# A change to a kernel

A Trainium2 kernel in raw Bass. Each change is traced through the code before it is run; then its result is given, and at the end why.

## The inputs

From the reference program:

~~~python
D_MODEL = 1024
BATCH = 1
SEQ = 256
DEPTH = 1
DEC_BATCH = 1
DEC_SEQ = 512
PAST_LEN = 128
N_META = 16
EPS = 1e-6
D_FF = 2816
SSD_D_INNER = D_MODEL
SSD_HEADDIM = 64
SSD_HEADS = SSD_D_INNER // SSD_HEADDIM
SSD_GROUPS = 4
SSD_STATE = 128
SSD_CONV = 5
SSD_CHUNK = 128
SSD_GN = SSD_GROUPS * SSD_STATE
SSD_CONV_DIM = SSD_D_INNER + 2 * SSD_GN
HG_WIDTH = D_MODEL
HG_HEADDIM = 128
HG_HEADS = HG_WIDTH // HG_HEADDIM
HG_CHUNK = 64
IN_WIDTHS = (SSD_D_INNER, SSD_CONV_DIM, 2 * SSD_HEADS, HG_WIDTH, 2 * HG_WIDTH, HG_WIDTH, HG_WIDTH, 2 * D_MODEL)
IN_COLS = sum(IN_WIDTHS)
kernel_name = 'hybrid_ssd_hgrn2_bidir_encoder'
_drawn_inputs = setup_inputs
def setup_inputs(seed: int = 0) -> dict:
    key = jax.random.key(seed)
    ks = jax.random.split(key, 26)
    nrm = lambda k, shape, scale: jax.random.normal(k, shape, jnp.float32) * scale
    gain = lambda k, shape: 1.0 + 0.05 * jax.random.normal(k, shape, jnp.float32)
    dt0 = jnp.exp(jax.random.uniform(ks[0], (DEPTH, 2, SSD_HEADS), jnp.float32, np.log(1e-3), np.log(1e-1)))
    return {
        'x_prompt': nrm(ks[1], (BATCH, SEQ, D_MODEL), 1.0),
        'x_sample': nrm(ks[2], (DEC_BATCH, DEC_SEQ, D_MODEL), 1.0),
        'meta_tokens': nrm(ks[3], (N_META, D_MODEL), 1.0),
        'ffn1_norm': gain(ks[4], (DEPTH, D_MODEL)),
        'ffn1_w_gate_up': nrm(ks[5], (DEPTH, D_MODEL, 2 * D_FF), D_MODEL ** -0.5),
        'ffn1_w_down': nrm(ks[6], (DEPTH, D_FF, D_MODEL), D_FF ** -0.5),
        'mix_norm': gain(ks[7], (DEPTH, D_MODEL)),
        'w_in': nrm(ks[8], (DEPTH, D_MODEL, IN_COLS), D_MODEL ** -0.5),
        'ssd_conv_w': nrm(ks[9], (DEPTH, SSD_CONV, SSD_CONV_DIM), SSD_CONV ** -0.5),
        'ssd_conv_b': nrm(ks[10], (DEPTH, SSD_CONV_DIM), 0.02),
        'ssd_dt_bias': dt0 + jnp.log(-jnp.expm1(-dt0)),
        'ssd_a_log': jnp.log(jax.random.uniform(ks[11], (DEPTH, 2, SSD_HEADS), jnp.float32, 1.0, 16.0)),
        'ssd_d': gain(ks[12], (DEPTH, SSD_HEADS)),
        'ssd_norm': gain(ks[13], (DEPTH, SSD_D_INNER)),
        'ssd_w_proj': nrm(ks[14], (DEPTH, SSD_D_INNER, D_MODEL), SSD_D_INNER ** -0.5),
        'hg_lb_table': nrm(ks[15], (2, DEPTH + 1, HG_WIDTH), 0.1),
        'hg_norm': gain(ks[16], (DEPTH, HG_WIDTH)),
        'hg_w_proj': nrm(ks[17], (DEPTH, HG_WIDTH, D_MODEL), HG_WIDTH ** -0.5),
        'w_out': nrm(ks[18], (DEPTH, D_MODEL, D_MODEL), D_MODEL ** -0.5),
        'ffn2_norm': gain(ks[19], (DEPTH, D_MODEL)),
        'ffn2_w_gate_up': nrm(ks[20], (DEPTH, D_MODEL, 2 * D_FF), D_MODEL ** -0.5),
        'ffn2_w_down': nrm(ks[21], (DEPTH, D_FF, D_MODEL), D_FF ** -0.5),
        'final_norm': gain(ks[22], (D_MODEL,)),
    }
def setup_inputs(seed=0):
    import zlib
    import numpy as np
    out = dict(_drawn_inputs(seed))
    spreads = {}
    factors = {'ssd_conv_b': 3.891,
     'ssd_d': 5.606,
     'hg_lb_table': 8.0,
     'hg_norm': 4.17,
     'ffn2_norm': 3.323}
    for name, (base, spread) in spreads.items():
        noise = np.random.default_rng([zlib.crc32(name.encode()), seed]).standard_normal(out[name].shape)
        drawn = base * np.exp(spread * noise) if base else spread * noise
        out[name] = __import__('jax').numpy.asarray(drawn.astype(out[name].dtype))
    for name, factor in factors.items():
        out[name] = (out[name] * factor).astype(out[name].dtype)
    return out
~~~

## The kernel

This version passes the check below. Parts that the changes do not touch are left out, as marked.

~~~python
from contextlib import ExitStack
import concourse.bass as bass
from concourse import mybir
P = 128
F32 = mybir.dt.float32
F32R = mybir.dt.float32r
I32 = mybir.dt.int32
ALU = mybir.AluOpType
ACT = mybir.ActivationFunctionType
D = 1024
KT = D // P
D_FF = 2816
N_META, N_P, N_S = 16, 256, 512
NT = N_META + N_P + N_S
NX = N_P + N_S
HEADS, GROUPS, HPG, STATE, PD = 16, 4, 4, 128, 64
TAPS = 5
HH = 8
EPS = 1e-6
BANK = 512
PC = 2 * BANK - NT
SPLIT = NT - BANK
# ... lines 23 to 25 left out
FF_GROUPS = [(0, 8), (8, 7), (15, 7)]
# ... lines 27 to 31 left out
CP = N_P // P
CO_CHUNK = [N_META + P * c + (0 if c < CP else 2 + N_META) for c in range(NC)]
META = NC
FFN_JOBS = sum(2 * n + KT for _, n in FF_GROUPS)
J_DT = FFN_JOBS
# ... lines 37 to 39 left out
J_PB = J_HG + 5 * HH
J_WO = J_PB + 2 * KT
J_FF2 = J_WO + KT
# ... lines 43 to 45 left out
def lin(s, n=0, i=None):
    return s if i is None else i * n + s
# ... lines 48 to 51 left out
        self.eng, self.sem, self.n, self.stride, self.i, self.start = eng, sem, 0, 0, None, 0
    def add(self, ins):
        ins.then_inc(self.sem, 1)
        self.n += 1
    def wait(self, back=0):
        self.eng.wait_ge(self.sem, lin(self.n - back, self.stride, self.i))
# ... lines 58 to 63 left out
def build(nc, x_prompt, x_sample, meta_tokens, ffn1_norm, ffn1_w_gate_up, ffn1_w_down, mix_norm, w_in,
# ... lines 65 to 67 left out
    with ctx:
        def sb(name, shape, dt=F32, where=ctx):
            return where.enter_context(nc.sbuf_tensor(name, shape, dt))
        def sem(name):
            return ctx.enter_context(nc.semaphore(name))
        xh = sb("xh", [P, KT, NT], F32R)
        xl = sb("xl", [P, KT, NT], F32R)
        raw = [sb(f"raw{s}", [P, KT, P]) for s in range(2)]
        whi = [sb(f"whi{s}", [P, KT, P], F32R) for s in range(2)]
        wlo = [sb(f"wlo{s}", [P, KT, P], F32R) for s in range(2)]
        vec_a = sb("vec_a", [P, P])
        vec_b = sb("vec_b", [P, 6 * KT])
        ident = sb("ident", [P, P])
        ones = sb("ones", [P, P])
# ... lines 82 to 88 left out
        dtb = sb("dtb", [2 * HEADS, 1])
        alog = sb("alog", [2 * HEADS, 1])
# ... lines 91 to 98 left out
        drow = sb("drow", [P, HEADS])
        acc = sb("acc", [P, NT])
        sq = [sb(f"sq{s}", [P, NT]) for s in range(2)]
        rs = sb("rs", [P, NT])
        tmp = [sb(f"tmp{s}", [P, NT]) for s in range(2)]
        cw = vec_a[:, 0:(TAPS + 1) * 16].rearrange("p (k t) -> p k t", t=16)
        lbt = vec_a[:, 96:128].rearrange("p (d l t) -> p d l t", d=2, l=2)
        norm_w = {n: vec_b[:, KT * k:KT * (k + 1)] for k, n in enumerate(["ffn1", "mix", "ssd", "hg", "ffn2", "final"])}
        def scope(make):
            with ExitStack() as s:
                return make(lambda name, shape, dt=F32: sb(name, shape, dt, s))
# ... lines 110 to 119 stand in the diff
            ci=[new(f"ci{s}", [P, CI]) for s in range(2)], ca=new("ca", [P, CO]),
            co=[new(f"co{s}", [P, CO]) for s in range(4)], gw=new("gw", [P, TAPS + 1, 4]), gn=new("gn", [P, 2]),
            gd=new("gd", [P, HPG]), gdt=new("gdt", [P, NC, 2, HPG]), gw_t=new("gw_t", [P, NC + 1, 2, HPG]),
            gcd=new("gcd", [P, NC, 2, HPG]), gec=new("gec", [P, NC, 2, HPG]),
            gah=new("gah", [P, NC, 2, HPG]), gal=new("gal", [P, NC, 2, HPG]),
# ... lines 125 to 132 left out
        m_h = scope(lambda new: dict(
# ... lines 134 to 137 left out
            reset=new("reset", [P, NT + 1]), dec=[new(f"dec{d}", [P, 2 * NC]) for d in range(2)],
            lo=new("hlo", [P, 2, 2]), nw=new("hnw", [P, 1]), turn=new("turn", [P, NC]),
            vt=new("vt", [P, NC + 1, P]), kt=[new(f"kt{d}", [P, NC + 1, P]) for d in range(2)],
            prev=[new(f"hprev{d}", [P, 2 * NC, P]) for d in range(2)],
            am=[[new(f"am{s}{d}", [P, P]) for d in range(2)] for s in range(2)]))
# ... lines 143 to 149 stand in the diff
        yoff = m_s["prev"][0]
        zs, ys = [v[:, 0:NX] for v in sq], [v[:, 0:NX] for v in tmp]
        gate, prod = zs, ys
        back = [v[:, 0:NX] for v in (rs, acc)]
        hg, hq = zs, ys
        dif, osq = rs, acc[:, 0:NX]
        slot = [ctx.enter_context(nc.psum_tensor(f"slot{s}", [P, 2 * BANK], F32)) for s in range(2)]
        aux2 = [ctx.enter_context(nc.psum_tensor(f"aux{s}", [P, 2 * BANK], F32)) for s in range(2)]
        out_ps = slot + aux2
        aux = [aux2[b // 2][:, BANK * (b % 2):BANK * (b % 2 + 1)] for b in range(4)]
        h_spill = nc.dram_tensor("h_spill", (P, KT, NX), F32, kind="Internal").ap()
        m_spill = nc.dram_tensor("m_spill", (KT, P, NX), F32, kind="Internal").ap()
        vec_in = sem("vec_in")
        const_ok = sem("const_ok")
# ... lines 164 to 170 stand in the diff
        w_hi, w_lo, w_lod = sem("w_hi"), sem("w_lo"), sem("w_lod")
        dense_done = sem("dense_done")
        slot_free = [sem(f"slot_free{s}") for s in range(2)]
        a_hi_ok, a_ok = sem("a_hi_ok"), sem("a_ok")
# ... lines 175 to 180 stand in the diff
        dt_exp, dt_ok, dt_mm, dt_tok, dt_sum, dt_dec, dt_all = (
            sem(n) for n in ("dt_exp", "dt_ok", "dt_mm", "dt_tok", "dt_sum", "dt_dec", "dt_all"))
        z_ok, conv_ok, co_ok, tr_mm, tr_ok = (sem(n) for n in ("z_ok", "conv_ok", "co_ok", "tr_mm", "tr_ok"))
        gat_ok, xw_ok, up_mm, up_ok = sem("gat_ok"), sem("xw_ok"), sem("up_mm"), sem("up_ok")
        off_mm, off_ok, yoff_ok = sem("off_mm"), sem("off_ok"), sem("yoff_ok")
        rh_ok, rl_ok, seg_mm, exp_ok = sem("rh_ok"), sem("rl_ok"), sem("seg_mm"), sem("exp_ok")
        cb_mm, cbm_ok, wy_ok = sem("cb_mm"), sem("cbm_ok"), sem("wy_ok")
# ... lines 188 to 198 left out
        UP_BANK = [2, 3, 0, 1, 2]
# ... lines 200 to 202 left out
        def wait(eng, sem_, n, v, G):
            if G[1] is not None or v + n * G[0] > 0:
                eng.wait_ge(sem_, lin(v + n * G[0], n, G[1]))
# ... lines 206 to 209 left out
        X_TILES = [(meta_tokens, 0, N_META, 0)] + [(x_prompt[0], P * c, P, N_META + P * c) for c in range(CP)] + \
            [(x_sample[0], P * c, P, N_META + N_P + P * c) for c in range(NC - CP)]
        FFNS = [(0, f1, 0, ffn1_w_gate_up[0], ffn1_w_down[0]), (J_FF2, f2, N_META, ffn2_w_gate_up[0], ffn2_w_down[0])]
# ... lines 213 to 218 left out
        def low_ready(eng, s, n=0, i=None):
            if LOD0 <= s <= LOD1:
                eng.wait_ge(w_lod, lin(s - LOD0 + 1, n, i))
            else:
                eng.wait_ge(w_lo, lin(s + 1 - (LODS if s > LOD1 else 0), n, i))
        block = ctx.enter_context(nc.Block())
        @block.sync
        def _(sp):
            def load(src, k, s, n=0, i=None):
                if s >= 2:
                    low_ready(sp, s - 2, n, i)
# ... lines 230 to 252 stand in the diff
                    with sp.Fori(first, k) as i:
                        load(w_gu[:, at(i, P, f * P)], KT, jg if jg >= 2 else 2, 2, i if jg >= 2 else i - 1)
                        load(w_gu[:, at(i, P, f * P + D_FF)], KT, jg + 1 if jg >= 2 else 3, 2, i if jg >= 2 else i - 1)
                    with sp.Fori(0, KT // 2) as i:
                        for c in range(2):
                            load(w_down[P * f:P * (f + k), at(i, 2 * P, c * P)], k, jd + c, 2, i)
# ... lines 259 to 294 left out
        def _(pe):
            def job(k, hi, lo, c0, off, s, n=0, i=None, ready=None, late=False):
                b = s % 2
                low_ready(pe, s, n, i)
                pe.wait_ge(slot_free[b], lin(s // 2, n // 2, i))
                order = (((whi, hi), (wlo, hi)), ((whi, lo),)) if late else (((whi, hi), (whi, lo), (wlo, hi)),)
                for q, products in enumerate(order):
                    for t in range(k):
                        if ready:
                            if q == 0:
                                pe.wait_ge(ready[0], ready[2] + t)
                            if q == len(order) - 1:
                                low = ready[1]
                                if isinstance(low, list):
                                    pe.wait_ge(low[t % 2], (ready[2] - 1) // 2 + t // 2 + 1)
                                else:
                                    pe.wait_ge(low, ready[2] + t)
                        for p, (w, x) in enumerate(products):
                            for u, v in halves(c0):
                                mm = pe.matmul(slot[b][:, PC + u:PC + v], w[b][:, t, :], x[:, t, u + off:v + off],
                                               start=(t == 0 and p == 0 and q == 0),
# ... lines 316 to 353 stand in the diff
                pe.wait_ge(dt_ok, 2)
                for c in range(NC + 1):
                    k, t = (P, N_META + P * c) if c < NC else (N_META, 0)
                    for q, v in enumerate((dtf, daf)):
                        mm = pe.transpose(aux[0][0:k, 64 * c + 32 * q:64 * c + 32 * (q + 1)], v[:, t:t + k], ident[0:32, 0:32])
                mm.then_inc(dt_mm, 1)
# ... lines 360 to 369 left out
            def ssd_turn(G):
                wait(pe, co_ok, 4, 3, G)
                wait(pe, exp_ok, 2 * NC, 0, G)
                for n in range(NC + 2):
# ... lines 374 to 376 left out
                    for q in range(3):
                        mm = pe.transpose(aux[n % 2][0:k, P * q:P * (q + 1)], m_s["co"][q][:, t:t + k], ident[:, :])
                    mm.then_inc(tr_mm, 1)
            def ssd_states(G):
                wait(pe, yz_ok, 2 * NC, 0, G)
                wait(pe, tr_ok, NC + 2, NC + 2, G)
                for n, (d, c) in enumerate(S_UPD):
# ... lines 384 to 388 left out
                    mm = pe.matmul(aux[UP_BANK[n // 2]][:, h:h + 2 * P], m_s["xbt"][0:k, q, 2 * P:3 * P], xws[n][0:k, :],
# ... lines 390 to 395 left out
                for c in range(NC):
                    t = CO_CHUNK[c]
                    mm = pe.matmul(aux[2 + c // 4][:, P * (c % 4):P * (c % 4 + 1)], m_s["co"][2][:, t:t + P], m_s["co"][3][:, t:t + P],
                                   start=True, stop=True)
                mm.then_inc(cb_mm, 1)
                for c in range(NC):
# ... lines 402 to 404 left out
                    for d in range(2):
                        if not (d == 1 and c in (CP - 1, NC - 1)):
                            mm = pe.matmul(aux[c % 2][:, 2 * P * d:2 * P * (d + 1)], m_s["co"][3][:, t:t + P], m_s["prev"][d][:, c, :],
# ... lines 408 to 501 left out
            def hg_outputs(j, i=None):
                def within(p):
# ... lines 504 to 508 left out
                    for d in range(2):
                        mm = pe.matmul(aux[1 - p % 2][:, P * d:P * (d + 1)], m_h["q"][d][2][:, t:t + P], m_h["q"][d][1][:, t:t + P],
# ... lines 511 to 514 left out
                for p in range(NC):
# ... lines 516 to 522 left out
                    for u in range(2):
                        c, t = 2 * p + u, N_META + P * p + 64 * u
                        for d in range(2):
                            if d == 1 and c in (2 * CP - 1, 2 * NC - 1):
                                continue
                            mm = pe.matmul(out[:, 64 * u:64 * u + 64], m_h["prev"][d][:, c, :], m_h["q"][d][0][:, t:t + 64],
                                           start=False, stop=True, skip_group_check=True)
                    mm.then_inc(o_mm, 1)
            def hg_sums(j, i=None):
                pe.wait_ge(osq_ok, lin(j + 1, 2, i))
                for u, v in halves(N_META):
                    mm = pe.matmul(aux2[0][:, PC + u:PC + v], ones[:, :], osq[:, u - N_META:v - N_META], start=True, stop=True)
# ... lines 535 to 558 left out
            for c in range(2, 4):
                job(KT, m_b["hi"], m_b["lo"], N_META, -N_META, J_PB + c, ready=(pa_hi, pa_lo, KT + 1), late=(c == 2))
            with pe.Fori(1, KT // 2) as i:
                gated(J_PB, m_b["hi"], m_b["lo"], (pa_hi, pa_lo, KT + 1), i)
# ... lines 563 to 573 stand in the diff
                    if t == KT - 1:
                        mm.then_inc(out_mm, 1)
            for c in range(4, NC):
                pe.wait_ge(out_ok[c % 2], (c - 4) // 2 + 1)
                for t in range(KT):
                    u = N_META + P * c
                    mm = pe.transpose(out_ps[c % 4][:, P * t:P * (t + 1)], f2["h"][:, t, u:u + P], ident[:, :])
                mm.then_inc(out_mm, 1)
        @block.scalar
        def _(act):
# ... lines 584 to 590 stand in the diff
                act.wait_ge(dense_done, lin(s + 1, n, i))
                act.activation(dst, slot[s % 2][:, PC + c0:], func).then_inc(slot_free[s % 2], 1)
            def rms(r, c0):
                act.preload_act_table_set("natural_log")
                act.wait_ge(norm_mm, r + 1)
                act.activation(rs[:, c0:], aux2[0][:, PC + c0:], ACT.Ln, bias=eps[:, 0:1], scale=1.0 / D).then_inc(rs_ln, 1)
                act.wait_ge(rs_ln, r + 1)
                act.activation(rs[:, c0:], rs[:, c0:], ACT.Exp, scale=-0.5).then_inc(rs_ok, 1)
            def normed(r, c0):
                for t in range(KT):
# ... lines 601 to 607 stand in the diff
                    for c in range(2):
                        if not (end and c == 1):
                            split(s + c + 1, 2, i)
                        if last:
                            act.wait_ge(slot_free[(s + c) % 2], lin((s + c) // 2 + 1, 1, i))
                            t = c if i is not None else KT - 2 + c
                            square(m["h"][:, t, c0:] if i is None else m["h"][:, bass.ds(i * 2 + c, 1), c0:],
                                   c, r, c0, t, 2, i)
                if s + KT == JOBS:
                    with act.Fori(0, KT // 2 - 1) as i:
                        pair(s, i)
                    pair(s + KT - 2, None, True)
# ... lines 620 to 651 stand in the diff
            own.add(act.activation(e[:, :], m_dt[0][:, :], ACT.Abs))
            own.wait()
            act.activation(e[:, :], e[:, :], ACT.Exp, scale=-1.0).then_inc(dt_exp, 1)
            def dt_decays():
                act.wait_ge(dt_sum, 1)
                act.activation(w_t[:, 0:NC, :, :], aux[1][:, 0:192].rearrange("p (c d h) -> p c d h", d=2, h=HEADS), ACT.Exp).then_inc(dt_dec, 1)
                act.activation(cd_t[:, :, :, :], aux[1][:, 192:384].rearrange("p (c d h) -> p c d h", d=2, h=HEADS), ACT.Exp).then_inc(dt_dec, 1)
# ... lines 659 to 839 left out
            with act.Fori(1, KT // 2) as i:
                split(J_PB + 1, 4, i)
                sigmoid(J_PB, 0, i)
                split(J_PB + 2, 4, i)
                sigmoid(J_PB, 1, i)
                split(J_PB + 3, 4, i)
# ... lines 846 to 855 stand in the diff
                if c >= 2:
                    act.wait_ge(out_done[c % 2], 16 * (c // 2))
                act.activation(f2["io"][c % 2][:, :], out_ps[c % 4][:, :], ACT.Copy).then_inc(out_ok[1], 1)
        @block.vector
        def _(dve):
            own = Tally(dve, dve_step)
            def one(ins):
# ... lines 863 to 870 stand in the diff
                dve.memset(acc[:, :], 0.0).then_inc(acc_ok, 1)
            def normed(h, w, r, q, c0):
                dve.wait_ge(rs_ok, r + 1)
                def low(t):
                    dve.wait_ge(xh_ok, KT * q + t + 1)
                    dve.tensor_tensor(xl[:, t, c0:], nb[t % 4][:, c0:], xh[:, t, c0:].bitcast(F32), ALU.subtract).then_inc(xn_ok[1], 1)
                for t in range(KT):
                    if t >= 4:
                        dve.wait_ge(xn_ok[t % 2], KT // 2 * q + t // 2 - 1)
                    dve.scalar_tensor_tensor(nb[t % 4][:, c0:], h[:, t, c0:], norm_w[w][:, t:t + 1], rs[:, c0:],
                                             ALU.mult, ALU.mult).then_inc(tmp_ok, 1)
                    if t in (2, 4, 6):
                        low(t - 1)
                low(KT - 1)
            def down(m, c0, s, r, last, scale):
                with dve.Fori(0, KT // 2) as i:
                    for c in range(2):
                        j = s + c
                        hm = m["h"][:, bass.ds(i * 2 + c, 1), c0:]
                        dve.wait_ge(dense_done, lin(j + 1, 2, i))
# ... lines 891 to 901 stand in the diff
                        dve.wait_ge(slot_free[b], lin((jg + 1) // 2 + 1, 1, i))
                        dve.wait_ge(a_hi_ok, lin(nf + f + 1, 1, i))
                        dve.tensor_tensor(m["al"][:, bass.ds(i, 1), c0:], m["p"][:, c0:], m["ah"][:, bass.ds(i, 1), c0:].bitcast(F32),
                                          ALU.subtract).then_inc(a_ok, 1)
                    last = n == len(FF_GROUPS) - 1
# ... lines 907 to 916 stand in the diff
                if q == 0:
                    own.add(ins)
# ... lines 919 to 921 left out
            one(dve.tensor_tensor(lbs[:, 3], lbs[:, 1], lbs[:, 2], ALU.add))
            one(dve.reciprocal(lbs[:, 3], lbs[:, 3]))
# ... lines 924 to 950 stand in the diff
            for b in range(2):
                dve.memset(m_s["ci"][b][:, :], 0.0).then_inc(z_ok, 1)
            dve.wait_ge(dt_exp, 1)
            one(dve.tensor_scalar(s2[:, :], e[:, :], 2.0, None, ALU.add))
# ... lines 955 to 996 left out
            def convolve(c, G):
# ... lines 998 to 1002 left out
                for k in range(1, TAPS):
                    ins = dve.scalar_tensor_tensor(ca[:, :], ci[:, k:k + CO], m_s["gw"][:, k, c:c + 1], ca[:, :], ALU.mult, ALU.add)
# ... lines 1005 to 1017 left out
            def ssd_states(G, s=None):
# ... lines 1019 to 1032 left out
                for c in range(NC):
                    wait(dve, off_mm, NC, c + 1, G)
                    two = c not in (CP - 1, NC - 1)
                    for d in range(1 + two):
                        ins = dve.tensor_tensor(heads4(prev[d][:, c, :]), heads4(aux[c % 2][:, 2 * P * d:2 * P * (d + 1)]),
# ... lines 1038 to 1069 left out
            def masked(k, G):
                units = S_STEPS[k][0]
                wait(dve, cbm_ok, 4, 4, G)
                for u in units:
# ... lines 1074 to 1076 left out
                    dve.tensor_tensor(v, v, cbm[:, d, c, :].unsqueeze(1).broadcast_to([P, HPG, P]), ALU.mult).then_inc(wy_ok, 1)
            def weighted(G):
                wait(dve, ya_ok, 2, 0, G)
                one(dve.tensor_copy(m_s["gn"][:, :], some(norm_w["ssd"], 2, 2, G)))
# ... lines 1081 to 1089 stand in the diff
            conv_vectors(first)
            scan_vectors(first)
            for c in range(4):
# ... lines 1093 to 1188 left out
            def hg_states(j, first, last, i=None):
# ... lines 1190 to 1194 left out
                for u, q, (d, c) in ((u, q, v) for u in range(first, last) for q, v in enumerate(H_BANKS[u])):
# ... lines 1196 to 1202 left out
                    else:
                        before = (0, -1) if d == 0 and c in (0, 2 * CP) else (d, c - 1 if d == 0 else c + 1)
                        w(kv_ok, U * j + H_UPD.index(before) + 1, U)
                        ins = dve.scalar_tensor_tensor(prev[d][:, c + 1 if d == 0 else c - 1, :], prev[d][:, c, :], dec[d][:, c:c + 1], up,
# ... lines 1207 to 1253 left out
            with dve.Fori(0, KT // 2) as i:
                for c in range(2):
# ... lines 1256 to 1260 left out
                    dve.wait_ge(slot_free[j % 2], lin(j // 2 + 1, 2, i))
                    dve.wait_ge(m_in[c], lin(16, 16, i))
                    dve.tensor_tensor(prod[c], prod[c], back[c], ALU.add).then_inc(mg_ok, 1)
                    dve.wait_ge(mg_ok, lin(c + 1, 2, i))
                    dve.wait_ge(mh_ok, lin(c + 1, 2, i))
                    t = bass.ds(i * 2 + c, 1)
# ... lines 1267 to 1274 stand in the diff
                h = f2["h"][:, t, N_META:]
                dve.scalar_tensor_tensor(h, h, norm_w["final"][:, t:t + 1], rs[:, N_META:], ALU.mult, ALU.mult).then_inc(tmp_ok, 1)
            for c in range(0, NC, 2):
# ... lines 1278 to 1280 left out
                dve.tensor_copy(f2["io"][c % 2][:, :], out_ps[c % 4][:, :]).then_inc(out_ok[0], 1)
        @block.gpsimd
        def _(pool):
# ... lines 1284 to 1296 left out
            for d in range(2):
                sg = 1 - 2 * d
                src = ones[:, :]
# ... lines 1300 to 1315 left out
                    low(s + count - 1)
            def normed(q, c0):
                for t in range(0, KT, 2):
# ... lines 1319 to 1330 stand in the diff
                wait(pool, gat_ok, 2, 2, G)
                wait(pool, up_mm, len(S_UPD) // 2, 0, G)
                for n, (d, c) in enumerate(S_UPD):
# ... lines 1334 to 1364 left out
            last = (GROUPS - 1, None)
# ... lines 1366 to 1398 left out
            with pool.Fori(0, KT // 2) as i:
# ... lines 1400 to 1403 left out
                for b in range(2):
                    pool.dma_start(back[b], m_spill[bass.ds(i * 2 + b, 1)].rearrange("a p n -> p (a n)")).then_inc(m_in[b], 16)
                low(J_PB + 3, 4, i)
                low(J_PB + 4, 4, i)
# ... lines 1408 to 1414 stand in the diff
        "hg_norm", "hg_w_proj", "w_out", "ffn2_norm", "ffn2_w_gate_up", "ffn2_w_down", "final_norm"]
_OUTS = [(1, 256, 1024), (1, 512, 1024)]
# ... lines 1417 to 1432 left out
~~~

## The check

Each version is built for the chip and then run in the instruction-level simulator with its race detector on. The run must end, and the outputs must be finite and agree with the reference within bounds. A version can fail by a data race, a semaphore race, a deadlock, NaN or inf, wrong values, a read of memory that it has not written, or a refusal by the build. The simulator fills memory that was never written with NaN and refuses most reads of bytes that still belong to an earlier tile. The race detector takes semaphore waits and drains, with what follows from them, as order. Queue order serves between TensorE's matmuls and transposes, except in the row-tile case below; on another engine it does not order a compute instruction's write after an earlier compute instruction's read, whatever the distance. It also counts as data races, when nothing orders them, two engines on one PSUM bank and 32-partition quadrant, reads included; two matmuls from different row tiles of one tiling mode into one bank and quadrant; and two Pool instructions in which different Q7 cores both read or both write the same 16 partitions, the cores being counted from each operand's start partition. A wait on an engine's compute instruction covers its earlier compute instructions. Most reads of SBUF or PSUM bytes last written under another tensor's name are refused, padding included.

## Change 1, to the kernel above

~~~diff
--- before.py
+++ after.py
@@ -110,10 +110,12 @@
         def ffn_mem(new, t):
             return dict(h=new(f"h{t}", [P, KT, NT]), t=new(f"gate{t}", [P, NT]), p=new(f"prod{t}", [P, NT]),
                         ah=new(f"ah{t}", [P, 8, NT], F32R), al=new(f"al{t}", [P, 8, NT], F32R),
-                        io=[new(f"io{t}_{s}", [P, D]) for s in range(2)],
-                        xs=new(f"xs{t}", [P, 2, D]), va=new(f"va{t}", [P, P]), vb=new(f"vb{t}", [6 * KT, P]))
+                        io=[new(f"io{t}_{s}", [P, D]) for s in range(2)])
         f1 = scope(lambda new: ffn_mem(new, 1))
         f2 = scope(lambda new: ffn_mem(new, 2))
+        f0 = scope(lambda new: dict(_pad=new("pad_x", [P, KT + 2, NT]), x=[new(f"x{n}", [P, D]) for n in range(7)],
+                                    xs=new("xs", [P, D]), va=new("va", [P, P]), vb=new("vb", [6 * KT, P]),
+                                    ss=new("ss", [P, 7]), dg=new("dg", [P, 7, P])))
         m_dt = scope(lambda new: [new(f"dtw{k}", [2 * HEADS, NT]) for k in range(7)])
         m_s = scope(lambda new: dict(
             ya=new("ya", [P, KT, NX]), _pad=new("pad_s", [P, KT * N_META]),
@@ -143,7 +145,6 @@
         m_b = scope(lambda new: dict(lo=new("yb_lo", [P, KT, NX], F32R), _pad=new("pad_b", [P, KT * N_META]),
                                      hi=new("yb_hi", [P, KT, NX], F32R), mh=new("mh", [P, KT, NX], F32R),
                                      ml=new("ml", [P, KT, NX], F32R)))
-        x_sq = f1["xs"].rearrange("p s (t k) -> p s t k", k=P)
         nb = tmp + sq
         xws = [m_s["xw"][:, n, :] for n in range(4)] + [m_s["co"][n // 3][:, 2 * P * (n % 3):2 * P * (n % 3 + 1)] for n in range(6)]
         cbm = m_s["prev"][1].rearrange("p c (d t) -> p d c t", d=2)
@@ -164,7 +165,7 @@
         vec_mm = sem("vec_mm")
         lb_sub, lb_exp, dec_ok = sem("lb_sub"), sem("lb_exp"), sem("dec_ok")
         vec_ok = sem("vec_ok")
-        x_in = [sem(f"x_in{s}") for s in range(2)]
+        x_in = [sem(f"x_in{s}") for s in range(7)]
         x_mm = sem("x_mm")
         x_ok = sem("x_ok")
         raw_in = [sem(f"raw_in{s}") for s in range(2)]
@@ -175,6 +176,8 @@
         sq_ok, acc_ok = sem("sq_ok"), sem("acc_ok")
         norm_mm, rs_ln, rs_ok = sem("norm_mm"), sem("rs_ln"), sem("rs_ok")
         tmp_ok, xh_ok = sem("tmp_ok"), sem("xh_ok")
+        ss_ok, dg_ok, vecs_ok, fx_hi, fx_lo = sem("ss_ok"), sem("dg_ok"), sem("vecs_ok"), sem("fx_hi"), sem("fx_lo")
+        gr_ok, gs_ok = sem("gr_ok"), sem("gs_ok")
         xn_ok = [sem("xn_even"), sem("xn_odd")]
         spill_out, spill_in = sem("spill_out"), sem("spill_in")
         dve_step, act_step, pool_step = sem("dve_step"), sem("act_step"), sem("pool_step")
@@ -230,23 +233,10 @@
                 sp.dma_start(raw[s % 2][:, 0:k, :], src.rearrange("(k p) m -> p k m", p=P)).then_inc(raw_in[s % 2], 16)
             def at(i, step, base):
                 return bass.ds(i * step + base if base else (i + 1) * step - step, P)
-            rows = lambda v: v.rearrange("a (t p) -> (a t) p", p=P)
-            for k in range(TAPS):
-                sp.dma_start(f1["va"][16 * k:16 * (k + 1), :], ssd_conv_w[0, k].rearrange("(t p) -> t p", p=P)).then_inc(vec_in, 16)
-            sp.dma_start(f1["va"][80:96, :], rows(ssd_conv_b)).then_inc(vec_in, 16)
-            sp.dma_start(f1["va"][96:128, :], hg_lb_table.rearrange("d l (t p) -> (d l t) p", p=P)).then_inc(vec_in, 16)
-            for k, v in enumerate((ffn1_norm, mix_norm, ssd_norm, hg_norm, ffn2_norm)):
-                sp.dma_start(f1["vb"][KT * k:KT * (k + 1), :], rows(v)).then_inc(vec_in, 16)
-            sp.dma_start(f1["vb"][5 * KT:6 * KT, :], final_norm.rearrange("(t p) -> t p", p=P)).then_inc(vec_in, 16)
-            sp.dma_start(dtb[:, :], ssd_dt_bias.rearrange("a d h -> (d h) a")).then_inc(vec_in, 16)
-            sp.dma_start(alog[:, :], ssd_a_log.rearrange("a d h -> (d h) a")).then_inc(vec_in, 16)
-            sp.dma_start(drow[:, :], ssd_d.broadcast_to([P, HEADS])).then_inc(vec_in, 16)
             for n, (src, r, k, _) in enumerate(X_TILES):
-                if n >= 2:
-                    sp.wait_ge(x_mm, n - 1)
-                sp.dma_start(f1["io"][n % 2][0:k, :], src[r:r + k, :]).then_inc(x_in[n % 2], 16)
-                if n < 2:
-                    load(FFNS[0][3][:, D_FF * n:D_FF * n + P], KT, n)
+                sp.dma_start(f0["x"][n][0:k, :], src[r:r + k, :]).then_inc(x_in[n], 16)
+                if n in (2, 4):
+                    load(FFNS[0][3][:, D_FF * (n // 2 - 1):D_FF * (n // 2 - 1) + P], KT, n // 2 - 1)
             def ffn(j0, _m, _c0, w_gu, w_down):
                 for n, f, k, jg, jd in ffn_groups(j0):
                     first = 1 if jg == 0 else 0
@@ -316,38 +306,58 @@
                                                stop=(t == k - 1 and q == len(order) - 1 and p == len(products) - 1))
                 mm.then_inc(dense_done, 1)
             def norm_sum(n, c0):
-                pe.wait_ge(acc_ok, 9 * (n + 1))
+                pe.wait_ge(acc_ok, 9 * n)
                 for u, v in halves(c0):
                     mm = pe.matmul(aux2[0][:, PC + u:PC + v], ones[:, :], acc[:, u:v], start=True, stop=True)
                 mm.then_inc(norm_mm, 1)
-            def ffn(j0, m, c0, r, nf):
+            def ffn(j0, m, c0, nf):
                 for n, f, k, jg, jd in ffn_groups(j0):
-                    if n == 0:
-                        for c in range(2):
-                            job(KT, xh, xl, c0, 0, jg + c, ready=(xh_ok, xn_ok, KT * r + 1), late=(c == 0))
+                    if n == 0 and j0:
+                        job(KT, xh, xl, c0, 0, jg, ready=(fx_hi, fx_lo, 2 * KT + 1), late=True)
+                        norm_sum(3, c0)
+                        job(KT, xh, xl, c0, 0, jg + 1)
                     with pe.Fori(1 if n == 0 else 0, k) as i:
                         for c in range(2):
                             job(KT, xh, xl, c0, 0, jg + c, 2, i)
                     with pe.Fori(0, KT // 2) as i:
                         for c in range(2):
                             job(k, m["ah"], m["al"], c0, 0, jd + c, 2, i, (a_hi_ok, a_ok, nf + f + 1))
-            pe.wait_ge(vec_in, 16 * 16)
             pe.wait_ge(const_ok, 1)
-            pe.transpose(aux[0][:, 0:P], f1["va"][:, :], ident[:, :])
-            pe.transpose(aux[0][:, P:P + 6 * KT], f1["vb"][:, :], ident[0:6 * KT, 0:6 * KT]).then_inc(vec_mm, 1)
-            for n, (_, _, k, _) in enumerate(X_TILES):
-                pe.wait_ge(x_in[n % 2], 16 * (n // 2 + 1))
+            def turned(n):
+                k = X_TILES[n][2]
+                pe.wait_ge(x_in[n], 16)
                 if n >= 2:
                     pe.wait_ge(x_ok, n - 1)
                 for t in range(KT):
-                    mm = pe.transpose(slot[n % 2][:, P * t:P * t + k], f1["io"][n % 2][0:k, P * t:P * (t + 1)], ident[0:k, 0:k])
+                    mm = pe.transpose(slot[n % 2][:, P * t:P * t + k], f0["x"][n][0:k, P * t:P * (t + 1)], ident[0:k, 0:k])
                 mm.then_inc(x_mm, 1)
-            pe.wait_ge(vec_ok, 1)
-            norm_sum(0, 0)
+            for n in range(3):
+                turned(n)
+            pe.wait_ge(vec_in, 16 * 16)
+            pe.transpose(aux[3][:, 0:P], f0["va"][:, :], ident[:, :])
+            pe.transpose(aux[3][:, P:P + 6 * KT], f0["vb"][:, :], ident[0:6 * KT, 0:6 * KT]).then_inc(vec_mm, 1)
+            for n in range(3, len(X_TILES)):
+                turned(n)
             pe.wait_ge(x_ok, len(X_TILES))
-            ffn(0, f1, 0, 0, 0)
+            def opening(b, u, v, base):
+                low_ready(pe, b)
+                for w, x, ready in ((whi, xh, fx_hi), (wlo, xh, fx_hi), (whi, xl, fx_lo)):
+                    for t in range(KT):
+                        pe.wait_ge(ready, base + t + 1)
+                        mm = pe.matmul(slot[b][:, PC + u:PC + v], w[b][:, t, :], x[:, t, u:v],
+                                       start=(w is whi and x is xh and t == 0), stop=(x is xl and t == KT - 1))
+                return mm
+            for b in range(2):
+                opening(b, 0, SPLIT, 0)
+            for n, (_, _, k, t) in enumerate(X_TILES):
+                pe.wait_ge(dg_ok, n + 1)
+                mm = pe.matmul(aux2[0][:, PC + t:PC + t + k], ones[0:k, :], f0["dg"][0:k, n, 0:k], start=True, stop=True)
+            mm.then_inc(norm_mm, 1)
+            for b in range(2):
+                opening(b, SPLIT, NT, KT).then_inc(dense_done, 1)
+            ffn(0, f1, 0, 0)
             norm_sum(1, 0)
-            job(KT, xh, xl, 0, 0, J_DT, ready=(xh_ok, xn_ok, KT + 1), late=True)
+            job(KT, xh, xl, 0, 0, J_DT, ready=(xh_ok, xn_ok, 1), late=True)
             dtf, daf = m_dt[5], m_dt[6]
             def dt_part():
                 pe.wait_ge(rs_ln, 2)
@@ -563,11 +573,10 @@
             with pe.Fori(0, KT // 2) as i:
                 for c in range(2):
                     job(KT, m_b["mh"], m_b["ml"], N_META, -N_META, J_WO + c, 2, i, (mh_ok, ml_ok, 1))
-            norm_sum(3, N_META)
-            ffn(J_FF2, f2, N_META, 2, D_FF // P)
+            ffn(J_FF2, f2, N_META, D_FF // P)
             norm_sum(4, N_META)
             for t in range(KT):
-                pe.wait_ge(tmp_ok, 3 * KT + t + 1)
+                pe.wait_ge(tmp_ok, KT + t + 1)
                 for c in range(4):
                     u = N_META + P * c
                     mm = pe.transpose(out_ps[c][:, P * t:P * (t + 1)], f2["h"][:, t, u:u + P], ident[:, :])
@@ -584,7 +593,7 @@
             own = Tally(act, act_step)
             def split(s, n=0, i=None):
                 act.wait_ge(raw_in[s % 2], lin(16 * (s // 2 + 1), 8 * n, i))
-                if s >= 1:
+                if s >= 2:
                     act.wait_ge(dense_done, lin(s - 1, n, i))
                 act.activation(whi[s % 2][:, :, :], raw[s % 2][:, :, :], ACT.Copy).then_inc(w_hi, 1)
             def read_out(s, n=0, i=None, dst=None, func=ACT.Copy, c0=0):
@@ -601,7 +610,7 @@
                     act.wait_ge(tmp_ok, KT * r + t + 1)
                     act.activation(xh[:, t, c0:], nb[t % 4][:, c0:], ACT.Copy).then_inc(xh_ok, 1)
             def square(src, b, r, c0, t, n=0, i=None):
-                act.wait_ge(acc_ok, lin(9 * r + t, n, i))
+                act.wait_ge(acc_ok, lin(9 * (r - 1) + t, n, i))
                 act.activation(sq[b][:, c0:], src, ACT.Square).then_inc(sq_ok, 1)
             def down(m, c0, s, r, last):
                 def pair(s, i, end=False):
@@ -620,32 +629,65 @@
                 else:
                     with act.Fori(0, KT // 2) as i:
                         pair(s, i)
-            def ffn(j0, m, c0, r):
+            def scaled(h, w, t, u, v):
+                act.activation(xh[:, t, u:v], h[:, t, u:v], ACT.Copy, scale=norm_w[w][:, t:t + 1]).then_inc(fx_hi, 1)
+            def ffn(j0, m, c0, r, nf):
                 for n, f, k, jg, jd in ffn_groups(j0):
-                    with act.Fori(0, k) as i:
-                        split(jg + 1, 2, i)
-                        act.wait_ge(slot_free[(jg + 1) % 2], lin((jg + 1) // 2, 1, i))
-                        read_out(jg, 2, i, m["t"][:, c0:], ACT.Silu, c0)
+                    def pair(i):
+                        if i is not None or n:
+                            split(jg + 1, 2, i)
+                        act.wait_ge(slot_free[jg % 2], lin(jg // 2 + 1, 1, i))
+                        act.activation(m["t"][:, c0:], m["t"][:, c0:], ACT.Silu).then_inc(gs_ok, 1)
                         split(jg + 2, 2, i)
                         act.wait_ge(slot_free[(jg + 1) % 2], lin((jg + 1) // 2 + 1, 1, i))
-                        act.activation(m["ah"][:, bass.ds(i, 1), c0:], m["p"][:, c0:], ACT.Copy).then_inc(a_hi_ok, 1)
+                        act.activation(m["ah"][:, slice(0, 1) if i is None else bass.ds(i, 1), c0:], m["p"][:, c0:], ACT.Copy).then_inc(a_hi_ok, 1)
+                    if n == 0:
+                        if j0:
+                            split(jg + 1)
+                            rms(r - 1, c0)
+                        pair(None)
+                    with act.Fori(0 if n else 1, k) as i:
+                        pair(i)
                     down(m, c0, jd, r, n == len(FF_GROUPS) - 1)
+            rows = lambda v: v.rearrange("a (t p) -> (a t) p", p=P)
+            for k in range(TAPS):
+                act.dma_start(f0["va"][16 * k:16 * (k + 1), :], ssd_conv_w[0, k].rearrange("(t p) -> t p", p=P)).then_inc(vec_in, 16)
+            act.dma_start(f0["va"][80:96, :], rows(ssd_conv_b)).then_inc(vec_in, 16)
+            act.dma_start(f0["va"][96:128, :], hg_lb_table.rearrange("d l (t p) -> (d l t) p", p=P)).then_inc(vec_in, 16)
+            for k, v in enumerate((ffn1_norm, mix_norm, ssd_norm, hg_norm, ffn2_norm)):
+                act.dma_start(f0["vb"][KT * k:KT * (k + 1), :], rows(v)).then_inc(vec_in, 16)
+            act.dma_start(f0["vb"][5 * KT:6 * KT, :], final_norm.rearrange("(t p) -> t p", p=P)).then_inc(vec_in, 16)
+            act.dma_start(dtb[:, :], ssd_dt_bias.rearrange("a d h -> (d h) a")).then_inc(vec_in, 16)
+            act.dma_start(alog[:, :], ssd_a_log.rearrange("a d h -> (d h) a")).then_inc(vec_in, 16)
+            act.dma_start(drow[:, :], ssd_d.broadcast_to([P, HEADS])).then_inc(vec_in, 16)
+            def squared(n):
+                k = X_TILES[n][2]
+                act.wait_ge(x_in[n], 16)
+                if n:
+                    act.wait_ge(ss_ok, n)
+                act.activation(f0["xs"][0:k, :], f0["x"][n][0:k, :], ACT.Square, accum_out=f0["ss"][0:k, n:n + 1]).then_inc(ss_ok, 1)
+            for n in range(3):
+                squared(n)
+            split(0)
+            act.wait_ge(x_ok, 3)
+            act.wait_ge(vecs_ok, 1)
+            for t in range(KT):
+                scaled(f1["h"], "ffn1", t, 0, SPLIT)
+            for n in range(3, 5):
+                squared(n)
+            split(1)
+            for n in range(5, 7):
+                squared(n)
+            act.wait_ge(x_ok, len(X_TILES))
+            for t in range(KT):
+                scaled(f1["h"], "ffn1", t, SPLIT, NT)
+            rms(0, 0)
             act.wait_ge(lb_sub, 1)
             act.activation(lbs[:, 1:3, :, :], lbs[:, 1:3, :, :], ACT.Exp).then_inc(lb_exp, 1)
             act.activation(aneg[:, :], alog[:, :], ACT.Exp).then_inc(lb_exp, 1)
-            for n, (_, _, k, t) in enumerate(X_TILES):
-                if n == 0:
-                    split(0)
-                act.wait_ge(x_ok, n + 1)
-                if n >= 2:
-                    act.wait_ge(acc_ok, n)
-                act.activation(x_sq[:, n % 2, :, 0:k], f1["h"][:, :, t:t + k],
-                               ACT.Square).then_inc(sq_ok, 1 + (n == len(X_TILES) - 1))
-            rms(0, 0)
+            ffn(0, f1, 0, 1, 0)
+            rms(1, 0)
             normed(0, 0)
-            ffn(0, f1, 0, 1)
-            rms(1, 0)
-            normed(1, 0)
             split(J_DT + 1)
             e = m_dt[1]
             act.wait_ge(slot_free[J_DT % 2], J_DT // 2 + 1)
@@ -846,10 +888,12 @@
                 split(J_PB + 4, 4, i)
                 merged(0, i)
                 merged(1, i)
-            down(f2, N_META, J_WO, 3, True)
-            rms(3, N_META)
-            normed(2, N_META)
-            ffn(J_FF2, f2, N_META, 4)
+            for t in range(KT):
+                split(J_WO + t + 1)
+                act.wait_ge(slot_free[(J_WO + t) % 2], (J_WO + t) // 2 + 1)
+                scaled(f2["h"], "ffn2", t, N_META, NT)
+                square(f2["h"][:, t, N_META:], t % 2, 3, N_META, t)
+            ffn(J_FF2, f2, N_META, 4, D_FF // P)
             rms(4, N_META)
             for c in range(1, NC, 2):
                 act.wait_ge(out_mm, c + 1)
@@ -863,8 +907,8 @@
                 own.add(ins)
                 own.wait()
             def squares_sum(r, c0, b, t, n=0, i=None):
-                dve.wait_ge(sq_ok, lin(KT * (r if r < 2 else r - 1) + t + 1, n, i))
-                dve.wait_ge(acc_ok, lin(9 * r + 1 + t, n, i))
+                dve.wait_ge(sq_ok, lin(KT * (r - 1 if r < 2 else r - 2) + t + 1, n, i))
+                dve.wait_ge(acc_ok, lin(9 * (r - 1) + 1 + t, n, i))
                 dve.tensor_tensor(acc[:, c0:], acc[:, c0:], sq[b][:, c0:], ALU.add).then_inc(acc_ok, 1)
             def clear_sum(r, used):
                 dve.wait_ge(*used)
@@ -891,11 +935,20 @@
                         dve.scalar_tensor_tensor(hm, slot[j % 2][:, PC + c0:], scale, hm, ALU.mult, ALU.add).then_inc(slot_free[j % 2], 1)
                         if last:
                             squares_sum(r, c0, c, c, 2, i)
+            def low_scaled(h, w, t, u, v, n):
+                dve.wait_ge(fx_hi, n)
+                dve.scalar_tensor_tensor(xl[:, t, u:v], h[:, t, u:v], norm_w[w][:, t:t + 1], xh[:, t, u:v].bitcast(F32),
+                                         ALU.mult, ALU.subtract).then_inc(fx_lo, 1)
             def ffn(j0, m, c0, r, nf):
+                dve.wait_ge(rs_ok, r)
                 for n, f, k, jg, jd in ffn_groups(j0):
                     with dve.Fori(0, k) as i:
                         b = (jg + 1) % 2
-                        dve.wait_ge(slot_free[jg % 2], lin(jg // 2 + 1, 1, i))
+                        dve.wait_ge(dense_done, lin(jg + 1, 2, i))
+                        dve.tensor_tensor(m["t"][:, c0:], slot[jg % 2][:, PC + c0:], rs[:, c0:], ALU.mult).then_inc(slot_free[jg % 2], 1)
+                        dve.wait_ge(gs_ok, lin(nf + f + 1, 1, i))
+                        dve.tensor_tensor(m["t"][:, c0:], m["t"][:, c0:], rs[:, c0:], ALU.mult).then_inc(gr_ok, 1)
+                        dve.wait_ge(gr_ok, lin(nf + f + 1, 1, i))
                         dve.wait_ge(dense_done, lin(jg + 2, 2, i))
                         dve.wait_ge(a_ok, lin(nf + f, 1, i))
                         dve.tensor_tensor(m["p"][:, c0:], m["t"][:, c0:], slot[b][:, PC + c0:], ALU.mult).then_inc(slot_free[b], 1)
@@ -907,10 +960,32 @@
                     if last:
                         clear_sum(r, (norm_mm, r))
                     down(m, c0, jd, r, last, 0.5)
-            dve.memset(acc[:, :], 0.0).then_inc(acc_ok, 1)
+            def copied(n):
+                _, _, k, t = X_TILES[n]
+                dve.wait_ge(x_mm, n + 1)
+                dve.tensor_copy(f1["h"][:, :, t:t + k], slot[n % 2][:, :].rearrange("p (t k) -> p t k", k=P)[:, :, 0:k]).then_inc(x_ok, 1)
+            def diagonal(n):
+                k = X_TILES[n][2]
+                dve.wait_ge(ss_ok, n + 1)
+                dve.tensor_scalar(f0["dg"][0:k, n, 0:k], ident[0:k, 0:k], f0["ss"][0:k, n:n + 1], None, ALU.mult).then_inc(dg_ok, 1)
+            for n in range(3):
+                copied(n)
+            dve.wait_ge(const_ok, 1)
             dve.wait_ge(vec_mm, 1)
-            own.add(dve.tensor_copy(vec_a[:, :], aux[0][:, 0:P]))
-            one(dve.tensor_copy(vec_b[:, :], aux[0][:, P:P + 6 * KT]))
+            own.add(dve.tensor_copy(vec_a[:, :], aux[3][:, 0:P]))
+            dve.tensor_copy(vec_b[:, :], aux[3][:, P:P + 6 * KT]).then_inc(vecs_ok, 1)
+            own.wait()
+            dve.wait_ge(vecs_ok, 1)
+            for n in range(3):
+                diagonal(n)
+            for n in range(3, len(X_TILES)):
+                copied(n)
+                for t in range(2 * n - 6, 2 * n - 4):
+                    low_scaled(f1["h"], "ffn1", t, 0, SPLIT, t + 1)
+            for n in range(3, len(X_TILES)):
+                diagonal(n)
+            for t in range(KT):
+                low_scaled(f1["h"], "ffn1", t, SPLIT, NT, KT + t + 1)
             one(dve.tensor_tensor(lbs[:, 0], lbt[:, :, 0, :], lbt[:, :, 1, :], ALU.max))
             for q in range(2):
                 ins = dve.tensor_tensor(lbs[:, 1 + q], lbt[:, :, q, :], lbs[:, 0], ALU.subtract)
@@ -924,27 +999,11 @@
             one(dve.tensor_tensor(lb[:, :, :], lbs[:, 1], lbs[:, 3], ALU.mult))
             dve.tensor_scalar(oml[:, :, :], lb[:, :, :], -1.0, 1.0, ALU.mult, ALU.add).then_inc(vec_ok, 1)
             dve.wait_ge(vec_ok, 1)
-            def square_sum(n):
-                _, _, k, t = X_TILES[n]
-                last = n == len(X_TILES) - 1
-                dve.wait_ge(sq_ok, n + 1 + last)
-                dve.tensor_reduce(acc[:, t:t + k], x_sq[:, n % 2, :, 0:k].rearrange("p t k -> p k t"), mybir.AxisListType.X,
-                                  ALU.add).then_inc(acc_ok, 1 + last)
-            for n, (_, _, k, t) in enumerate(X_TILES):
-                dve.wait_ge(x_mm, n + 1)
-                dve.tensor_copy(f1["h"][:, :, t:t + k], slot[n % 2][:, :].rearrange("p (t k) -> p t k", k=P)[:, :, 0:k]).then_inc(x_ok, 1)
-                if n == 0:
-                    dve.wait_ge(acc_ok, 1)
-                else:
-                    square_sum(n - 1)
-            square_sum(len(X_TILES) - 1)
-            dve.wait_ge(x_ok, len(X_TILES))
-            normed(f1["h"], "ffn1", 0, 0, 0)
             ffn(0, f1, 0, 1, 0)
-            normed(f1["h"], "mix", 1, 1, 0)
+            normed(f1["h"], "mix", 1, 0, 0)
             dx, e, s, s2, poly, dtf, daf = m_dt
             dve.wait_ge(spill_out, 16)
-            dve.wait_ge(tmp_ok, 2 * KT)
+            dve.wait_ge(tmp_ok, KT)
             dve.wait_ge(dense_done, J_DT + 1)
             dve.tensor_scalar(dx[:, :], slot[J_DT % 2][0:32, PC:], dtb[:, 0:1], None, ALU.add).then_inc(slot_free[J_DT % 2], 1)
             clear_sum(2, (norm_mm, 2))
@@ -1081,9 +1140,9 @@
                 wait(dve, yz_ok, 2 * NC, 2 * NC, G)
                 for q in range(2):
                     one(dve.tensor_tensor(rs[:, N_META:], ys[q], ys[q], ALU.mult))
-                    wait(dve, acc_ok, 2, 9 * 2 + 1 + q, G)
+                    wait(dve, acc_ok, 2, 9 + 1 + q, G)
                     dve.tensor_tensor(acc[:, N_META:], acc[:, N_META:], rs[:, N_META:], ALU.add).then_inc(acc_ok, 1)
-                    wait(dve, acc_ok, 2, 9 * 2 + 2 + q, G)
+                    wait(dve, acc_ok, 2, 9 + 2 + q, G)
                     ya = some(m_s["ya"].rearrange("p t n -> p n t"), 2, 1, G, q).rearrange("p n t -> p t n")
                     dve.tensor_scalar(ya, ys[q], m_s["gn"][:, q:q + 1], None, ALU.mult).then_inc(ya_ok, 1)
             first, last = (0, None), (GROUPS - 1, None)
@@ -1267,8 +1326,14 @@
                     dve.tensor_tensor(m_b["ml"][:, t, :], prod[c], m_b["mh"][:, t, :].bitcast(F32), ALU.subtract).then_inc(ml_ok, 1)
             clear_sum(3, (mg_ok, KT))
             dve.wait_ge(spill_in, 16)
-            down(f2, N_META, J_WO, 3, True, 1.0)
-            normed(f2["h"], "ffn2", 3, 2, N_META)
+            for t in range(KT):
+                j = J_WO + t
+                hm = f2["h"][:, t, N_META:]
+                dve.wait_ge(dense_done, j + 1)
+                dve.scalar_tensor_tensor(hm, slot[j % 2][:, PC + N_META:], 1.0, hm, ALU.mult, ALU.add).then_inc(slot_free[j % 2], 1)
+                dve.wait_ge(slot_free[j % 2], j // 2 + 1)
+                low_scaled(f2["h"], "ffn2", t, N_META, NT, 2 * KT + t + 1)
+                squares_sum(3, N_META, t % 2, t)
             ffn(J_FF2, f2, N_META, 4, D_FF // P)
             dve.wait_ge(rs_ok, 5)
             for t in range(KT):
@@ -1319,12 +1384,11 @@
                     pool.wait_ge(xh_ok, KT * q + t + 1)
                     pool.tensor_tensor(xl[:, t, c0:], nb[t % 4][:, c0:], xh[:, t, c0:].bitcast(F32), ALU.subtract).then_inc(xn_ok[0], 1)
             low(0)
-            normed(0, 0)
             lows(1, J_DT)
             for b in range(2):
                 pool.wait_ge(slot_free[(J_DT - 1 - b) % 2], (J_DT - 1 - b) // 2 + 1)
             pool.dma_start(h_spill, f1["h"][:, :, N_META:]).then_inc(spill_out, 16)
-            normed(1, 0)
+            normed(0, 0)
             low(J_DT + 1)
             h4 = lambda v: v.rearrange("p (h q) -> p h q", h=HPG)
             def ssd_weighted(G):
@@ -1408,7 +1472,6 @@
             pool.wait_ge(dense_done, J_WO)
             pool.dma_start(f2["h"][:, :, N_META:], h_spill).then_inc(spill_in, 16)
             lows(J_WO + 1, KT)
-            normed(2, N_META)
             lows(J_FF2 + 1, FFN_JOBS - 1)
 _INS = ["x_prompt", "x_sample", "meta_tokens", "ffn1_norm", "ffn1_w_gate_up", "ffn1_w_down", "mix_norm", "w_in",
         "ssd_conv_w", "ssd_conv_b", "ssd_dt_bias", "ssd_a_log", "ssd_d", "ssd_norm", "ssd_w_proj", "hg_lb_table",
~~~

### Trace

1. Hunks, in order.
- `ffn_mem` loses `xs`, `va`, `vb`. New scope `f0` holds `_pad`, seven `x`, `xs`, `va`, `vb`, `ss`, `dg`.
- `x_sq` goes. `x_in` grows to 7. New semaphores are `ss_ok`, `dg_ok`, `vecs_ok`, `fx_hi`, `fx_lo`, `gr_ok`, `gs_ok`.
- SP: vector loads move to ACT; x tiles load without waits; weights 0 and 1 go at n=2 and n=4.
- PE: `norm_sum` waits `9 * n`; `turned`, `opening` and dg matmuls are new; vector transposes use `aux[3]`; FFN2 puts `norm_sum(3)` between jobs.
- ACT: `split` waits from s>=2; `square` uses r-1; `scaled` and `pair` are new; the J_WO loop is unrolled.
- DVE: `acc_ok` and `sq_ok` bases shift; `low_scaled`, `copied`, `diagonal` are new; rs is applied to the gate.
- Pool: two `normed` calls go. `tmp_ok` counts drop to KT.

2. Does `f0` overwrite live bytes of `f1`? `_pad` is (8+2)*784 = 7840 floats, which is exactly `h`, `t`, `p`. So `x` starts where `ah1` starts. `x` takes 7168, and the rest 1024+128+48+7+896. That sums to 9271 floats, under the 12544 of `ah`+`al`. The first `ah` write is by ACT after `rms(0, 0)`, which waits `norm_mm` 1. PE raised that after all transposes and after `dg_ok` 7, and each `diagonal(n)` waited `ss_ok` n+1. So ACT's reads of `x`, PE's reads of `x`, `va`, `vb`, `dg` and DVE's reads of `ss` are finished. `al` is written by DVE after `a_hi_ok`, which follows that chain.

3. Are there reads of unwritten bytes? Tile 0 has k=16: `ss[0:16, 0]`, `dg[0:16, 0, 0:16]` and `x0[0:16]` are written and read over the same extents. `copied` covers columns 0-16, then 128 each to 784, so all of `h` is written. `acc` loses its opening memset, but `clear_sum(1, ...)` writes it before `squares_sum(1, ...)`, which waits `acc_ok` 1. Nothing is read unwritten.

4. Do the dg matmuls give the row norms? `ones[0:k].T @ dg` puts ss[j] in column j on every partition. Outputs start at 240, 256, 384, 512, and so on; none crosses a bank at 512. Each is a lone `start=True, stop=True`, so clearing a bank's bits harms none of the others. Tile 0 contracts 16 rows and the others 128, all from row 0, so these are not different row tiles of one mode. `rms` reads 240 to 1024.

5. Opening order. SPLIT = 784-512 = 272 = 16+256, exactly tiles 0-2.
- ACT scales columns 0-272 after `x_ok` 3 and `vecs_ok` 1, giving `fx_hi` 1-8. DVE emits t = 0,1 / 2,3 / 4,5 / 6,7 beside copies 3-6, giving `fx_lo` 8.
- DVE reads of its own `h` writes: the `fx_hi` wait carries ACT's `x_ok` wait, 3 for the first half and 7 for the second.
- PE waits base+t+1 with base 0, then 8. Slot columns are 240-512, then 512-1024, so each accumulation group has its own bank.
- Both halves run before `dense_done` rises, once per b.

6. Is there a cycle at the start? `turned(5)` needs `x_ok` 4, i.e. `copied(3)`. Before it DVE needs `vec_mm` (PE, behind `turned(2)` and the DMAs) and `ss_ok` 3 (ACT's first work). `copied(4)` sits behind `low_scaled` needing `fx_hi` 2, which ACT issues after `x_ok` 3 and `split(0)`. `split(0)` needs only a DMA. ACT's `x_ok` 7 wait follows all seven squares, so `diagonal` is fed. PE's opening of b=1 needs `split(1)`, which is before that wait. The body of Pool's `low` is left out. No cycle appears in the printed lines.

7. `if s >= 2` in `split`: at jg=0 the loop calls `split(1, 2, i)` for i=1..7, so the wait `dense_done >= 2i` vanishes. Can ACT overwrite `whi[1]` while job 2i-1 reads it? The preceding `pair` ends with `slot_free[1]` at lin(1, 1, i-1) = i. DVE's i-th increment there follows its wait `dense_done` lin(2, 2, i-1) = 2i. For i=1, `pair(None)` waits `slot_free[1]` 1, hence `dense_done` 2. For i=7, `slot_free[1]` 7 gives `dense_done` 14. The lost wait is implied.

8. FFN loop buffers. DVE writes `t`, raising `slot_free[jg%2]`; ACT waits it at jg//2+1+i, applies Silu and raises `gs_ok`; DVE multiplies by rs and waits its own `gr_ok`; then it forms `p`. Could the next trip's `t` write race DVE's own read of `t` for `p`? The retained `dve.wait_ge(slot_free[b], lin((jg + 1) // 2 + 1, 1, i))` waits for that read. Counts nf+f+i+1 run 1..22, then 23..44. The algebra is silu(g*rs)*rs*u, as required because the jobs now use unnormalised h*w.

9. Shifted counts. `acc_ok`: r=1 clears at 1 and ends at 9; r=2 clears at 10 and ends at 18, with `weighted` waiting 10+q and 11+q; r=3 ends at 27; r=4 at 36. `norm_sum(n)` waits 9n. `sq_ok` bases are 0, 8 and 16 for r = 1, 3, 4. `square` waits 9(r-1)+t, the second-last sum, which frees `sq[b]`. `tmp_ok`: mix gives 8 and the final 9-16, matched by `KT + t + 1`. Mix uses q=0, and job J_DT waits `xh_ok` t+1 and `xn_ok` t//2+1. Any absolute wait on these in left-out lines cannot be read.

10. J_WO and FFN2. DVE updates `h[t]` and waits its own `slot_free`; ACT waits the same value, then writes `xh` and `sq[t%2]`. DVE then waits `fx_hi` 16+t+1 for `xl`, and `sq_ok` 8+t+1. Could `sq[0]` at t=0 (wait only 18) still be in use as `gate`? The `slot_free` raised by DVE comes after its merge work. PE job J_FF2 waits `fx_hi` and `fx_lo` 17+t; then `norm_sum(3)` waits 27. ACT does `split(J_FF2+1)`, then `rms(3)`; DVE waits `rs_ok` 4. In `pair(None)` the split is skipped since it is already done. DVE's later `h` write follows `fx_lo`, through PE to `dense_done`.

11. Removed waits. PE's `vec_ok` wait guarded DVE's read of `aux[0]`; the transposes now sit in `aux[3]`, and `vecs_ok` guards `norm_w` on ACT and DVE. `vec_in` still totals 5+1+1+5+1+3 = 16 DMAs, and `alog` stays behind `lb_sub`. The mix `xh`, `xl` and `nb` rewrites wait on `rs_ok` 2, `tmp_ok` or `xh_ok`, after `norm_sum(1)`, hence after the FFN1 matmuls and sums.

12. Operand legality: `ACT.Copy` with a `[P, 1]` fp32 scale is an ACTIVATE with a pointer scale; the Trainium skill's ScalarE page allows scale as a per-partition pointer. Copy gets special operand handling, which leaves a little doubt about the builder. Square with `accum_out`, and `tensor_scalar` with a `[P, 1]` scalar, are ordinary forms.

13. No printed line yields a fault. The riskiest access is the `whi[1]` overwrite in step 7, closed by the `slot_free[(jg + 1) % 2]` wait ending the preceding `pair`. Residual doubt rests on left-out waits and the Copy scale. The forecast is a pass.

Verdict before the run: it passes the check (chance of passing: 79 in 100).

### Result

The version passed the check.

## Why change 1 passed

A near version failed with a data race:

~~~text
RaceCondition: Single-core race (core 0)
WRITE(xs) without proper synchronization with prior op WRITE(xs) which is Activation instruction #17, but this WRITE is only synchronized with Activation instructions through #0.
Prior Instruction I-6756 : ACT Activation wait:S[x_in0]>=16 out=[dt.float32@xs_set:[[1024, 16], [1, 1024]], dt.float32@ss_set:[[7, 16], [1, 1]]] in=[dt.float32@x0_set:[[1024, 16], [1, 1024]], 0, 1, 0] func=ActivationFunctionType.Square  update:S[ss_ok]++1
[cut]
~~~

From that version to this one:

~~~diff
--- before.py
+++ after.py
@@ -664,4 +664,6 @@
                 k = X_TILES[n][2]
                 act.wait_ge(x_in[n], 16)
+                if n:
+                    act.wait_ge(ss_ok, n)
                 act.activation(f0["xs"][0:k, :], f0["x"][n][0:k, :], ACT.Square, accum_out=f0["ss"][0:k, n:n + 1]).then_inc(ss_ok, 1)
             for n in range(3):
~~~

The place most likely to break is the scratch tile `xs`. All seven calls of `squared(n)` write it through `f0["xs"][0:k, :]`, although only `accum_out` is used. There is one `xs` for seven input tiles, so consecutive Squares on ScalarE write the same bytes. `act.wait_ge(ss_ok, n)` keeps this right: each Square increments `ss_ok` once, so before Square n the n earlier ones have completed, for n = 1 to 6.

The near version lacks `if n:` and that wait. Its message names instruction I-6756, an Activation that waits on `x_in0`, writes 16 partitions of `xs` and increments `ss_ok`: tile 0's Square. The unordered later write is not named; it is likely tile 1's Square, whose remaining wait, on `x_in[1]`, orders it only after a DMA. The message calls it synchronized with Activation instructions only "through #0", while the earlier write is #17.

The deciding rule comes from the check and the message: off TensorE, a second compute instruction's write to the same bytes on the same queue must be ordered after the first by a wait or an explicit drain, or by what follows from them. The semaphore increment and wait come from the code. No printed line reads `xs`, so what the missing wait would do on a chip is not run. Elsewhere, `slot_free` waits stand in for the `dense_done` wait dropped from `split(1, 2, i)`.

The trace in hindsight. No step decided the outcome fully. Steps 5 to 8 close the opening order, the start-up cycle, the `whi[1]` overwrite and the gate buffers soundly, but none tests the repeated writes of `xs`. Step 12 accepts "Square with `accum_out`" as a form and does not look at its main output, and step 13 names `whi[1]` as riskiest instead.

Step 2 is false: "the rest, 1024+128+48+7+896" and "9271 floats". `vb` is `[6 * KT, P]`, so it takes 128 floats per partition, not 48; the sum is 9351, still under 12544.

The pass settles for the simulator the doubts about Copy with a pointer scale and about left-out waits. Steps 6, 9, 10 and 13 rested partly on left-out lines.

To carry over. When a change adds several ScalarE activations that share one discard tile as their main output and keep only `accum_out`, check that a semaphore wait or an explicit drain, or what follows from them, orders each later write after the earlier one.
